# A change to a kernel

A Trainium2 kernel in raw Bass. Each change is traced through the code before it is run; then its result is given, and at the end why.

## The inputs

From the reference program:

~~~python
D_MODEL = 1024
BATCH = 1
SEQ = 2048
DEPTH = 1
HEAD_DIM = 64
N_HEADS_A = 8
N_HEADS_B = 8
WIDTH_A = N_HEADS_A * HEAD_DIM
WIDTH_B = N_HEADS_B * HEAD_DIM
MIX_WIDTH = WIDTH_A + WIDTH_B
IN_SIZES = (WIDTH_A, WIDTH_A, WIDTH_A, WIDTH_B, WIDTH_B, WIDTH_B, MIX_WIDTH)
IN_COLS = sum(IN_SIZES)
DILATED_CONFIGS = ((128, 1), (512, 4), (2048, 16))
BLK = 128
N_BUCKETS = 32
MAX_DISTANCE = 2048
LN_EPS = 1e-5
DEEPNORM_ALPHA = (2.0 * DEPTH) ** 0.25
DEEPNORM_BETA = (8.0 * DEPTH) ** -0.25
kernel_name = "hybrid_dilated_stickbreaking_deepnorm"
_drawn_inputs = setup_inputs
def setup_inputs(seed: int = 0) -> dict:
    key = jax.random.key(seed)
    ks = jax.random.split(key, 10)
    x = jax.random.normal(ks[0], (BATCH, SEQ, D_MODEL), jnp.float32)
    ln0_g = 1.0 + 0.02 * jax.random.normal(ks[1], (D_MODEL,), jnp.float32)
    ln0_b = 0.02 * jax.random.normal(ks[2], (D_MODEL,), jnp.float32)
    col_scale = np.ones((IN_COLS,), np.float32)
    offs = np.concatenate([[0], np.cumsum(IN_SIZES)])
    col_scale[offs[2]:offs[3]] = DEEPNORM_BETA
    col_scale[offs[5]:offs[6]] = DEEPNORM_BETA
    w_in = (jax.random.normal(ks[3], (DEPTH, D_MODEL, IN_COLS), jnp.float32)
            * (D_MODEL ** -0.5) * jnp.asarray(col_scale))
    w_out = (jax.random.normal(ks[4], (DEPTH, MIX_WIDTH, D_MODEL), jnp.float32)
             * (MIX_WIDTH ** -0.5) * DEEPNORM_BETA)
    b_out = 0.02 * jax.random.normal(ks[5], (DEPTH, D_MODEL), jnp.float32)
    ln_g = 1.0 + 0.02 * jax.random.normal(ks[6], (DEPTH, D_MODEL), jnp.float32)
    ln_b = 0.02 * jax.random.normal(ks[7], (DEPTH, D_MODEL), jnp.float32)
    rel_bias = 0.5 * jax.random.normal(ks[8], (N_BUCKETS, N_HEADS_A), jnp.float32)
    return {"x": x, "ln0_g": ln0_g, "ln0_b": ln0_b, "w_in": w_in, "w_out": w_out,
            "b_out": b_out, "ln_g": ln_g, "ln_b": ln_b, "rel_bias": rel_bias}
def setup_inputs(seed=0):
    import zlib
    import numpy as np
    out = dict(_drawn_inputs(seed))
    spreads = {}
    factors = {'ln0_b': 2.73, 'b_out': 3.228, 'ln_g': 2.74, 'ln_b': 2.868, 'rel_bias': 8.0}
    for name, (base, spread) in spreads.items():
        noise = np.random.default_rng([zlib.crc32(name.encode()), seed]).standard_normal(out[name].shape)
        drawn = base * np.exp(spread * noise) if base else spread * noise
        out[name] = __import__('jax').numpy.asarray(drawn.astype(out[name].dtype))
    for name, factor in factors.items():
        out[name] = (out[name] * factor).astype(out[name].dtype)
    return out
~~~

## The kernel

This version passes the check below. Parts that the changes do not touch are left out, as marked.

~~~python
from contextlib import ExitStack
import numpy as np
import concourse.bass as bass
from concourse import mybir
F32 = mybir.dt.float32
F32R = mybir.dt.float32r
ALU = mybir.AluOpType
ACT = mybir.ActivationFunctionType
T = 2048
D = 1024
DH = 64
HEADS = 8
# ... lines 13 to 15 left out
P = 128
KD = D // P
TB = T // P
CH = 512
NCH = T // CH
QB = CH // P
# ... lines 22 to 62 left out
class Memory:
# ... lines 64 to 66 left out
    def sb(self, name, shape, dtype=F32):
        return self.stack.enter_context(self.nc.sbuf_tensor(name, shape, dtype))
    def ps(self, name, shape=(P, CH)):
        return self.stack.enter_context(self.nc.psum_tensor(name, list(shape), F32))
    def ring(self, name, n, shape, dtype=F32):
        return [self.sb(f"{name}{i}", shape, dtype) for i in range(n)]
    def banks(self, name, n):
        return [self.ps(f"{name}{i}") for i in range(n)]
    def sems(self, name, n):
        return [self.sem(f"{name}{i}") for i in range(n)]
    def sem(self, name):
        self.semaphores.append(self.stack.enter_context(self.nc.semaphore(name)))
        return self.semaphores[-1]
SEGMENTS = (("qk", 3 * WIDTH, 2 * WIDTH, 8), ("vb", 5 * WIDTH, 0, 4), ("va", 2 * WIDTH, 0, 4),
            ("gate", GATE_COL + WIDTH, WIDTH, 4), ("qk", 0, 0, 8), ("gate", GATE_COL, 0, 4))
TILES = [(kind, row + P * j, j) for kind, _, row, tiles in SEGMENTS for j in range(tiles)]
W_TILES = 20
A_TILES = len(TILES) - W_TILES
HALF = KD // 2
PASSES = 2
LEAD = 4
PAIRS = (W_TILES - LEAD) // 2
PRODUCTS = 7
RING = 9
SUMS = 7
# ... lines 92 to 98 stand in the diff
    BANK = (0, 1, 2, 3, 0, 1, 3)
    T2_, T1_, T3_, T4_ = range(4)
# ... lines 101 to 117 stand in the diff
        if kind in ("vb", "va"):
            V_INDEX[n] = len(V_INDEX)
    V_RESULTS = list(V_INDEX)
# ... lines 121 to 126 stand in the diff
        return PER_PASS * p + LEAD * chunk + t
    def led(p, s, t):
        return p * (STEPS * LEAD + PRODUCTS * PAIRS) + s * LEAD + t + 1
    def made(p, i, r):
        return p * (STEPS * LEAD + PRODUCTS * PAIRS) + STEPS * LEAD + PRODUCTS * i + r + 1
# ... lines 132 to 139 left out
        elif i in VALUE_PAIRS:
# ... lines 141 to 147 left out
    def block_split(p, i, r):
        return p * (LEAD + PRODUCTS * PAIRS) + LEAD + PRODUCTS * i + SPLIT_ORDER.index(r) + 1
    def slot_of(p, e):
        return (p * (2 * LEAD + PRODUCTS * PAIRS) + e) % RING
    def emptied(p, e):
        e -= RING
        if e < 0:
            if p == 0:
                return 0
            p, e = p - 1, e + 2 * LEAD + PRODUCTS * PAIRS
        if e < 2 * LEAD:
# ... lines 159 to 173 stand in the diff
        g_col = m.sb("g_col", [P, KD])
# ... lines 175 to 185 stand in the diff
        F, p1, tin = spare[:5], spare[5], spare[6:]
        x_loaded = m.sems("x_loaded", 2 * QB)
# ... lines 188 to 191 left out
        xh_done, tp_done = m.sem("xh_done"), m.sem("tp_done")
        shift_step, shift_done, x_first_done = m.sem("shift_step"), m.sem("shift_done"), m.sem("x_first_done")
# ... lines 194 to 200 stand in the diff
        first_done, second_done = m.sem("first_done"), m.sem("second_done")
# ... lines 202 to 208 stand in the diff
            s = slot_of(p, e) * HALF
            return slice(s, s + HALF)
        def f_tile(p, i, c):
            return F[{C11: 0, C21: 1 + i % 2, C12: 3, C22: 4}[c]]
        def source(n):
            p, rest = divmod(n, PER_PASS)
            if rest < 2 * LEAD:
                chunk, t = divmod(rest, LEAD)
# ... lines 217 to 219 left out
        def values_ready(n):
            p, rest = divmod(n, PER_PASS)
            i, c = divmod(rest - 2 * LEAD, 4)
            return sum_done, summed(p, i, WHOLE[c])
        def toe_row(c):
# ... lines 225 to 237 stand in the diff
            elif kind == "gate":
# ... lines 239 to 245 stand in the diff
                            va_d[1][j, :, ch, :].rearrange("(b p) x -> p b x", p=P),
                            va_d[2][j, cols, :].rearrange("(b p) x -> p b x", p=P)):
                    sp.dma_start(dst, src).then_inc(done, 16)
        def close(sp, c):
# ... lines 250 to 265 stand in the diff
        def _(sp):
            def load_x(n):
# ... lines 268 to 279 stand in the diff
            for t in range(LEAD):
                load_lead(t)
            for n in range(QB):
                load_x(QB + n)
            sp.wait_ge(rb_set, 2)
            sp.dma_start(rb[0:N_BUCKETS, :], rel_bias).then_inc(rb_loaded, 16)
            for p in range(PASSES):
                if p > 0:
                    sp.wait_ge(second_done, result(p - 1, PAIRS - 1, C22) + 1)
# ... lines 289 to 325 stand in the diff
                            return
                if p + 1 < PASSES:
                    for c in (C12, C21, C22):
                        store(sp, result(p, PAIRS - 1, c))
        @block.gpsimd
        def _(pool):
            def root(n):
                chunk, m = divmod(n, QB)
# ... lines 334 to 336 left out
                if chunk % 2 == 0:
                    if chunk > 0 and m == 0:
                        pool.wait_ge(x_first_done, QB * (chunk // 2))
                    pool.tensor_scalar(shift[:, m:m + 1], mv[:, n, 0:1], -1.0, None, ALU.mult).then_inc(shift_step, 1)
# ... lines 341 to 369 left out
        def _(pe):
            def transposes(p, s):
                chunk, k = 2 * p + s // KD, K_OF[s]
# ... lines 373 to 395 left out
            def lead(p, s):
                chunk, k = s // KD, K_OF[s]
# ... lines 398 to 418 left out
            def product(p, i, r):
# ... lines 420 to 432 left out
                last.then_inc(used, 1)
            def transpose_values(n):
                v = V_INDEX[n]
                if KIND[n] == "vb":
                    pe.wait_ge(tin_done, V_VB.index(n) + 1)
                    src = tin[V_VB.index(n) % 2]
                else:
# ... lines 440 to 447 stand in the diff
                    pe.wait_ge(second_done, early(n // PER_PASS, 1, LEAD - 1) + 1)
                for b in range(QB):
                    last = pe.transpose(vtp[v % V_SLOTS][:, b * P:(b + 1) * P], src[:, b * P:(b + 1) * P], ident[:])
                last.then_inc(vtp_done, 1)
            V_VB = [n for n in V_RESULTS if KIND[n] == "vb"]
            pe.wait_ge(ident_step, 2)
            for p in range(PASSES):
# ... lines 455 to 457 left out
                for s in range(STEPS):
                    lead(p, s)
                    if s + T_SLOTS < STEPS:
                        transposes(p, s + T_SLOTS)
                for i in range(PAIRS):
                    for r in range(PRODUCTS):
                        product(p, i, r)
                        if r == 4 and i in VALUE_PAIRS:
# ... lines 466 to 476 stand in the diff
        def _(act):
# ... lines 478 to 480 left out
            def high_lead(p, t):
                act.wait_ge(lead_loaded[t], 16 * (p + 1))
                if p > 0:
                    act.wait_ge(used, emptied(p, 2 * t + 1))
                s = slot_of(p, 2 * t) * HALF
# ... lines 486 to 492 stand in the diff
                    src = sums[r].rearrange("p (k c) -> p k c", k=HALF)
                if p > 0 or i > 0 or r != A11:
                    act.wait_ge(used, emptied(p, 2 * LEAD + PRODUCTS * i + r))
                act.activation(w_hi[:, w_block(p, 2 * LEAD + PRODUCTS * i + r), :], src, ACT.Copy).then_inc(w_hi_done, 1)
            def produce(p, s):
                chunk, k = s // KD, K_OF[s]
                act.wait_ge(tp_done, STEPS * p + s + 1)
                if p > 0 and s == 0:
                    act.wait_ge(h_stored, 16 * H_PIECES)
                    act.wait_ge(used, made(p - 1, PAIRS - 1, S1))
                if p > 0 and s == HALF:
                    act.wait_ge(used, made(p - 1, PAIRS - 1, PRODUCTS - 1))
                whole = full[(k < HALF) == (chunk == 1)][:, k, :]
                act.activation(whole, tp[s % T_SLOTS][:], ACT.Identity,
                               scale=g_col[:, k:k + 1], bias=b_col[:, k:k + 1]).then_inc(full_done, 1)
                act.wait_ge(full_done, STEPS * p + s + 1)
                act.activation(h_hi[chunk][:, k, :], whole, ACT.Copy).then_inc(hi_done, 1)
            def high_t(p, j, which):
# ... lines 511 to 515 left out
                act.activation(h_hi[tile][:, k + j, :], full[tile - 2][:, k + j, :], ACT.Copy).then_inc(t_hi_done, 1)
            def copy_p1(p, i):
                act.wait_ge(used, made(p, i, 0))
                if i > 0:
                    act.wait_ge(sum_done, summed(p, i - 1, U2))
# ... lines 521 to 542 stand in the diff
                    act.activation(hi, src, ACT.Sigmoid).then_inc(first_done, 1)
            def norm_first(n):
                m = n % QB
                act.wait_ge(shift_done, QB * (n // (2 * QB)) + m + 1)
                act.activation(x_even[m][:], x_even[m][:], ACT.Identity, scale=rstd[:, n:n + 1], bias=shift[:, m:m + 1]) \
                    .then_inc(x_first_done, 1)
# ... lines 549 to 552 left out
            for p in range(PASSES):
# ... lines 554 to 575 left out
                for i in range(PAIRS):
                    for r in range(PRODUCTS):
# ... lines 578 to 600 left out
                        else:
                            if r == 0:
                                high_block(p, i, S4)
                                high_block(p, i, S2)
                            if r == 1:
                                high_block(p, i, S1)
# ... lines 607 to 624 stand in the diff
                                               scale=1.0 / SCALE).then_inc(toe_out, 1)
                        if p + 1 < PASSES and i == PAIRS - 1 and r == 6:
                            produce(p + 1, 0)
                            produce(p + 1, 1)
            first(result(PASSES - 1, PAIRS - 1, C21))
        @block.vector
        def _(dve):
            V_VB = [n for n in V_RESULTS if KIND[n] == "vb"]
            def moments(n):
                dve.wait_ge(x_loaded[n % (2 * QB)], 16 * (n // (2 * QB) + 1))
                for half in range(2):
                    last = dve.bn_stats(stats[n % 2][:, 6 * half:6 * half + 6],
                                        x_tile(n)[:, half * CH:(half + 1) * CH])
                last.then_inc(stats_done, 1)
                dve.wait_ge(stats_done, n + 1)
                dve.bn_aggr(mv[:, n, :], stats[n % 2][:]).then_inc(mv_done, 1)
# ... lines 641 to 649 left out
            def low_block(p, i, r):
                dve.wait_ge(w_hi_done, block_split(p, i, r))
                if r in (A11, A12, A22):
                    src = raw[r == A22][:, 0:HALF, :] if r == A11 else raw[r == A22][:, HALF:KD, :]
                else:
                    src = sums[r].rearrange("p (k c) -> p k c", k=HALF)
                s = w_block(p, 2 * LEAD + PRODUCTS * i + r)
                dve.tensor_tensor(w_lo[:, s, :], src, w_hi[:, s, :].bitcast(F32), ALU.subtract).then_inc(w_split, 1)
            def low_h(p, s):
                chunk, k = s // KD, K_OF[s]
# ... lines 660 to 680 left out
            def weigh(p, i, which):
                n = 4 * (PAIRS * p + i)
# ... lines 683 to 689 stand in the diff
                elif which == S1:
                    dve.wait_ge(s_done, n + 1)
                    dve.tensor_tensor(sums[S1], a21, a22, ALU.add).then_inc(s_done, 1)
                elif which == S2:
                    dve.wait_ge(s_done, n + 2)
                    dve.tensor_tensor(sums[S2], sums[S1], a11, ALU.subtract).then_inc(s_done, 1)
                else:
                    dve.wait_ge(s_done, n + 3)
                    dve.tensor_tensor(sums[S4], a12, sums[S2], ALU.subtract).then_inc(s_done, 1)
# ... lines 699 to 735 left out
            def second(n):
                kind = KIND[n]
                dve.wait_ge(first_done, n + 1)
# ... lines 739 to 753 stand in the diff
                else:
                    last = dve.tensor_tensor(lo, src, hi, ALU.mult)
                last.then_inc(second_done, 1)
# ... lines 757 to 759 left out
            for p in range(PASSES):
# ... lines 761 to 800 left out
                for i in range(PAIRS):
                    last_of_pass = p + 1 < PASSES and i == PAIRS - 1
                    for r in range(PRODUCTS):
# ... lines 804 to 807 left out
                        if r == 4:
# ... lines 809 to 816 stand in the diff
                            combine(p, i, SUM12)
                        if i == 0:
                            if r == 0:
                                low_block(p, 0, A12)
# ... lines 821 to 838 left out
                            if r == 4:
                                low_t(p, 2, T3_)
                                low_t(p, 3, T3_)
                                low_block(p, 0, S3)
# ... lines 843 to 848 stand in the diff
                        else:
                            if r == 0:
# ... lines 851 to 853 left out
                                low_block(p, i, S4)
                                low_block(p, i, S2)
                            if r == 1:
                                low_block(p, i, S1)
# ... lines 858 to 876 stand in the diff
                            differences(result(p, i - 1, (C12, C21, C22)[r]))
                        if PAIR_KIND[i] == "vb" and r == 3:
# ... lines 879 to 884 stand in the diff
            combine(PASSES - 1, PAIRS - 1, SUM21)
# ... lines 886 to 892 stand in the diff
        self.last_first, self.last_second = last_first, last_second
        self.weights_split = weights_split
        self.used, self.made = used, made
        self.sums, self.vend_stored, self.stores = sums, vend_stored, stores
# ... lines 897 to 901 left out
class HeadTiles:
    QK_LOADS = 5
    FIRST_LOADS = NCH * QK_LOADS
    def __init__(self, nc, stack, h_hi, h_lo, h_last):
        m = Memory(nc, stack)
        hi, lo = h_hi[:].rearrange("p k c -> p (k c)"), h_lo[:].rearrange("p k c -> p (k c)")
        last = h_last[:].rearrange("p k c -> p (k c)")
# ... lines 909 to 917 left out
        for tiles, name in ((self.k_both, "k_both"), (self.q_hi2, "q_hi2"), (self.q_lo0, "q_lo0")):
# ... lines 919 to 930 left out
        for dst, src in pairs:
# ... lines 932 to 934 left out
    def load_qk(self, sp, qk_hi_d, qk_lo_d, head, par, loaded, cols=slice(0, T)):
# ... lines 936 to 946 left out
def stick_phase(nc, block, front, heads, a_stored, y_stored, h_hi, h_lo, w_tiles, h_d, qk_hi_d, qk_lo_d, gate_d, dv_d, vend_d,
# ... lines 948 to 950 left out
    STEPS = len(UNITS) * QB
# ... lines 952 to 954 left out
    W_SLOTS, Z_SLOTS, T_SLOTS, PART_SLOTS, Q_SLOTS = 12, 2, 2, 4, 3
# ... lines 956 to 959 left out
    FIRST = KD * 3
    H_PIECES = 4
# ... lines 962 to 967 left out
    def deal():
# ... lines 969 to 977 left out
        done, out = 0.227 * FIRST, []
# ... lines 979 to 986 left out
    def a_group(a):
        kind, row, _ = TILES[W_TILES + a % A_TILES]
# ... lines 989 to 992 left out
    with ExitStack() as stack:
# ... lines 994 to 1011 left out
        for slot in range(Q_SLOTS):
# ... lines 1013 to 1015 left out
        st = m.ring("st_a", 2, [P, 2 * CH])
# ... lines 1017 to 1039 left out
        def store_a(sp, a):
            kind, row, ch = a_group(a)
            cols = slice(ch * CH, (ch + 1) * CH)
            sp.wait_ge(a_second, a + 1)
            hi, lo = st[a % 2][:, 0:CH], st[a % 2][:, CH:2 * CH]
# ... lines 1045 to 1053 left out
        def _(sp):
# ... lines 1055 to 1063 left out
            def load_q(n):
                if n >= Q_SLOTS:
                    sp.wait_ge(z_done, LAST[n - Q_SLOTS] + 1)
                h, g = divmod(n, NCH)
                row, cols = Q_ROW + h * DH, slice(g * CH, (g + 1) * CH)
                for dst, src in ((q_hi2[n % Q_SLOTS][0:DH, :], qk_hi_d), (q_hi2[n % Q_SLOTS][DH:P, :], qk_hi_d),
                                 (q_lo0[n % Q_SLOTS][0:DH, :], qk_lo_d)):
                    sp.dma_start(dst.bitcast(F32), src[row:row + DH, cols]).then_inc(q_loaded[n % Q_SLOTS], 16)
# ... lines 1072 to 1087 left out
            def load_h(ch, piece):
                sp.wait_ge(a_done, A_TILES * (ch - 1))
                part, piece = divmod(piece, H_PIECES)
                ks = slice(piece * KD // H_PIECES, (piece + 1) * KD // H_PIECES)
                tile = (h_hi, h_lo)[part][ch % 2]
                sp.dma_start(tile[:, ks, :].bitcast(F32), h_d[ch - 2, part, :, ks, :]).then_inc(h_loaded[ch % 2], 16)
# ... lines 1094 to 1101 left out
                heads.load_bias(sp, toe_d, 0, 0)
            later = {}
# ... lines 1104 to 1110 stand in the diff
            for c in range(NCH):
                plan(10 + 6 * c, load_k, 1, c)
                plan(13 + 6 * c, load_dv, 1, c)
# ... lines 1114 to 1136 left out
            sp.wait_ge(front.used, front.made(PASSES - 1, last - 1, PRODUCTS - 1))
            load_k(0, 0)
            load_k(0, 1)
            sp.wait_ge(*front.weights_split)
            load_wa(0)
            load_wa(1)
            sp.wait_ge(front.used, front.made(PASSES - 1, last, 3))
# ... lines 1144 to 1154 stand in the diff
            front.settle(sp)
            sp.dma_start(ends[:], vend_d.rearrange("(h d) b -> d h b", d=DH)).then_inc(ends_loaded, 16)
# ... lines 1157 to 1163 left out
        def _(pool):
            def split_wa(a):
                pool.wait_ge(wa_loaded[a % 2], 16 * (a // 2 + 1))
                if a >= 2:
                    pool.wait_ge(a_done, a - 1)
                pool.tensor_copy(wa_hi[a % 2][:], wa_raw[a % 2][:]).then_inc(wa_hi_done, 1)
# ... lines 1170 to 1175 stand in the diff
            split_wa(1)
            pool.wait_ge(wa_split, 2)
            pool.wait_ge(front.used, front.made(PASSES - 1, PAIRS - 1, 5))
            for slot in range(Q_SLOTS):
                pool.memset(q_lo0[slot][DH:P, :].bitcast(F32), 0.0).then_inc(q_zeros_set, 1)
# ... lines 1181 to 1211 left out
        def _(pe):
# ... lines 1213 to 1250 left out
            def project(steps):
                for step in steps:
                    a, rest = divmod(step, KD * 3)
                    k, part = divmod(rest, 3)
# ... lines 1255 to 1279 left out
        def _(act):
# ... lines 1281 to 1297 left out
            def first(a):
# ... lines 1299 to 1301 left out
                hi = st[a % 2][:, 0:CH]
# ... lines 1303 to 1320 left out
        def _(dve):
# ... lines 1322 to 1349 left out
            def second(a):
                dve.wait_ge(a_first, a + 1)
                hi, lo = st[a % 2][:, 0:CH], st[a % 2][:, CH:2 * CH]
# ... lines 1353 to 1378 left out
def dilated_phase(nc, block, stick, heads, tail, w_out, qk_hi_d, qk_lo_d, gate_d, va_d, toe_d, ident, y_d):
    TURN_HEADS = 2
    PAIRS = HEADS // TURN_HEADS
    NTILE = TB
    ORDER = (2, 1, 0)
# ... lines 1384 to 1386 left out
    def make_bunches():
        out = []
        for c in ORDER:
            tiles, size = tiles_of(c), (4 if c == 2 else 2)
# ... lines 1391 to 1400 left out
    STEPS = TURN_HEADS * NB
    PER_BANK = CH // DH
# ... lines 1403 to 1408 left out
    NEG_SLOTS, SCORE_SLOTS, PART_SLOTS = 2, 4, 8
    BANKS_AFTER = [[bank for bank in range(OBANKS)
                    if bank in [bank_of(t[0], t[1]) for t in bunch if t[1] % PER_BANK == PER_BANK - 1]] for bunch, _ in BUNCHES]
    with ExitStack() as stack:
# ... lines 1413 to 1431 left out
        s_done, min_done, exp_done = m.sem("s_done"), m.sem("min_done"), m.sem("exp_done")
# ... lines 1433 to 1614 left out
        def _(act):
# ... lines 1616 to 1625 left out
            def take_out(it, par, bank, b):
                n = par * OBANKS + bank
                act.wait_ge(pv_done, PART_SLOTS + at(it, STEPS, b + 1))
                c, part = ORDER[bank // (NTILE // PER_BANK)], bank % (NTILE // PER_BANK)
# ... lines 1630 to 1763 left out
class Tail:
    K_ORDER = (4, 5, 6, 7, 0, 1, 2, 3)
    FIRST, AHEAD, RAW = 3, 2, 3
    K_AHEAD = 4
    def __init__(self, nc, stack, heads, h_hi, h_lo):
# ... lines 1769 to 1777 left out
        hi, lo = h_hi[:].rearrange("p k c -> p (k c)"), h_lo[:].rearrange("p k c -> p (k c)")
# ... lines 1779 to 1790 left out
        self.raw_loaded, self.y_loaded = m.sems("wo_raw_loaded", self.RAW), m.sem("y_ahead_loaded")
# ... lines 1792 to 1813 left out
def output_phase(nc, block, banks, tail, x, mv_all, rstd_all, y_d, w_out, ident, ln0_g, ln0_b, b_out, ln_g, ln_b, out):
    FIRST, AHEAD, RAW, K_ORDER, K_AHEAD = tail.FIRST, tail.AHEAD, tail.RAW, tail.K_ORDER, tail.K_AHEAD
# ... lines 1816 to 1821 left out
    Y_SLOTS = 2
    SPLIT_BEHIND = {n: n + FIRST + 1 for n in range(1, 5)}
    SPLIT_BEHIND.update({n: n + FIRST for n in range(6, TB - FIRST)})
    with ExitStack() as stack:
# ... lines 1826 to 1880 left out
        def _(sp):
            def load_y(n):
                if n >= FIRST + Y_SLOTS:
                    sp.wait_ge(y_split, n - FIRST - Y_SLOTS + 1)
                slot, cols = n % Y_SLOTS, slice(n * P, (n + 1) * P)
# ... lines 1886 to 1889 left out
            def load_x(n):
                if n >= FIRST:
                    sp.wait_ge(sum_done, HALVES * (n - FIRST + 1))
                sp.dma_start(base[n % FIRST], x[n * P:(n + 1) * P, :]).then_inc(x_loaded[n % FIRST], 16)
# ... lines 1894 to 2149 left out
def build(nc, x, ln0_g, ln0_b, w_tiles, w_out, b_out, ln_g, ln_b, rel_bias, onehot, mask, out):
# ... lines 2151 to 2154 left out
    va_d = [nc.dram_tensor("va1_d", [HEADS // 2, P, TB, 2 * DH], F32),
            nc.dram_tensor("va4_d", [HEADS // 2, CH, NCH, 2 * DH], F32),
            nc.dram_tensor("va16_d", [HEADS // 2, T, 2 * DH], F32)]
# ... lines 2158 to 2160 left out
    h_d = nc.dram_tensor("h_d", [2, 2, P, KD, CH], F32)
    with ExitStack() as stack:
# ... lines 2163 to 2165 left out
        stack.enter_context(nc.sbuf_tensor("gap_before_h", [P, 16], F32))
        toe_sent = Memory(nc, stack).sem("toe_sent")
        with ExitStack() as held:
            h_hi = [held.enter_context(nc.sbuf_tensor("h_hi0", [P, KD, CH], F32R))]
# ... lines 2170 to 2203 left out
    x2, w_tiles = lay_out(x, w_in)
# ... lines 2205 to 2220 left out
~~~

## The check

Each version is built for the chip and then run in the instruction-level simulator with its race detector on. The run must end, and the outputs must be finite and agree with the reference within bounds. A version can fail by a data race, a semaphore race, a deadlock, NaN or inf, wrong values, a read of memory that it has not written, or a refusal by the build. The simulator fills memory that was never written with NaN and refuses most reads of bytes that still belong to an earlier tile.

## Change 1, to the kernel above

~~~diff
--- before.py
+++ after.py
@@ -92,7 +92,7 @@
 def front_phase(nc, block, x, w_tiles, ln_g, ln_b, rel_bias, onehot, toe_d, qk_hi_d, qk_lo_d, gate_d, va_d, dv_d,
                 vend_d, h_d, toe_sent, ident, mv, rstd, h_hi, h_lo, full, lead_raw):
     STEPS = 2 * KD
-    ST_SLOTS, T_SLOTS, V_SLOTS = 2, 2, 2
+    ST_SLOTS, T_SLOTS, V_SLOTS = 3, 2, 2
     K_OF = list(range(KD)) + [k for j in range(HALF) for k in (j, HALF + j)]
     A11, A12, S4, S2, S1, S3, A22 = range(PRODUCTS)
     OPERAND = ((0, 0), (0, HALF), (1, HALF), (2, HALF), (2, 0), (3, 0), (3, HALF))
@@ -101,17 +101,18 @@
     SUM11, U2, U4, U3, SUM22, SUM12, SUM21 = range(SUMS)
     T_PLACE = ((2, HALF), (2, 0), (3, 0), (3, HALF))
     T_OF = {S2: T2_, S1: T1_, S3: T3_, A22: T4_}
+    FIRST_TILE = (4, 12, 8, 6, 14, 10, 16, 18)
     RESULTS = []
     for p in range(PASSES):
         RESULTS += [(t, 2 * p) for t in range(LEAD)] + [(t, 2 * p + 1) for t in range(LEAD)]
         for i in range(PAIRS):
-            a, b = LEAD + 2 * i, LEAD + 2 * i + 1
+            a, b = FIRST_TILE[i], FIRST_TILE[i] + 1
             RESULTS += [(a, 2 * p), (a, 2 * p + 1), (b, 2 * p), (b, 2 * p + 1)]
     KIND = [TILES[t][0] for t, _ in RESULTS]
     PER_PASS = 2 * LEAD + 4 * PAIRS
     C11, C12, C21, C22 = range(4)
     WHOLE = {C11: SUM11, C12: SUM12, C21: SUM21, C22: SUM22}
-    PAIR_KIND = [TILES[LEAD + 2 * i][0] for i in range(PAIRS)]
+    PAIR_KIND = [TILES[FIRST_TILE[i]][0] for i in range(PAIRS)]
     VALUE_PAIRS = [i for i in range(PAIRS) if PAIR_KIND[i] in ("vb", "va")]
     V_INDEX = {}
     for n, kind in enumerate(KIND):
@@ -121,6 +122,18 @@
     VB_TILES = KIND.count("vb")
     VB_LAST = max(n for n, kind in enumerate(KIND) if kind == "vb")
     STORES = {"qk": 2, "gate": 1, "vb": 1, "va": 3}
+    SLOT, EARLIER, STORED = [], [], []
+    latest = [None] * ST_SLOTS
+    for n, kind in enumerate(KIND):
+        pair = (n % PER_PASS - 2 * LEAD) // 4
+        usable = 2 if kind == "vb" or pair >= PAIRS - 2 else 3
+        slot = min(range(usable), key=lambda k: -1 if latest[k] is None else latest[k])
+        SLOT.append(slot)
+        EARLIER.append(latest[slot])
+        STORED.append(16 * STORES[kind] + (0 if latest[slot] is None else STORED[latest[slot]]))
+        latest[slot] = n
+    ALL_STORED = [STORED[n] for n in latest]
+    HALF_STORED = max(STORED[n] for n in range(PER_PASS) if SLOT[n] == 2)
     def result(p, i, c):
         return PER_PASS * p + 2 * LEAD + 4 * i + c
     def early(p, chunk, t):
@@ -159,15 +172,13 @@
             return led(p, STEPS - 1 if e % 2 else STEPS - 2, e // 2)
         i, r = divmod(e - 2 * LEAD, PRODUCTS)
         return made(p, i, r)
-    def stored_by(n):
-        return 16 * sum(STORES[KIND[i]] for i in range(n % ST_SLOTS, n + 1, ST_SLOTS))
     with ExitStack() as stack:
         m = Memory(nc, stack)
         x_even = m.ring("x_sb", QB, [P, D])
         w_hi = m.sb("w_hi", [P, RING * HALF, P], F32R)
         w_lo = m.sb("w_lo", [P, RING * HALF, P], F32R)
         x_odd = m.ring("x_odd", QB, [P, D])
-        st = m.ring("st", ST_SLOTS, [P, 2 * CH])
+        st = m.ring("st", ST_SLOTS - 1, [P, 2 * CH])
         stats = m.ring("stats", 2, [P, 12])
         neg_half = m.sb("neg_half", [P, 1])
         shift = m.sb("shift", [P, QB])
@@ -175,11 +186,12 @@
         b_col = m.sb("b_col", [P, KD])
         rb = m.sb("rb", [N_BUCKETS + 1, HEADS])
         vend = m.sb("vend", [P, 4, TB])
+        st_low = m.sb("st_low", [P, CH])
         tp = m.banks("ln_tp", T_SLOTS)
         acc = m.banks("proj", 4)
         vtp = m.banks("vtp", V_SLOTS)
         EVEN_BANKS, ODD_BANKS = (vtp[0], vtp[1], acc[0], acc[1]), (acc[2], acc[3], vtp[0], vtp[1])
-        toe_ps = (tp[0], tp[1], vtp[0])
+        toe_ps = (tp[0], tp[1], tp[0])
         raw = [x_even[t][:].rearrange("p (k c) -> p k c", k=KD) for t in range(2)]
         sums = {S1: x_even[1][:, 0:CH], S2: x_even[2][:, 0:CH], S4: x_even[2][:, CH:D], S3: x_even[3][:, 0:CH]}
         spare = [x_odd[i // 2][:, (i % 2) * CH:(i % 2 + 1) * CH] for i in range(2 * QB)]
@@ -194,7 +206,7 @@
         full_done, hi_done, lo_done = m.sem("h_full_done"), m.sem("h_hi_done"), m.sem("h_lo_done")
         t13_done, t24_done, t_hi_done, t_lo_done = m.sem("t13_done"), m.sem("t24_done"), m.sem("t_hi_done"), m.sem("t_lo_done")
         toe_mm, toe_out = m.sem("toe_mm"), m.sem("toe_out")
-        lead_loaded, raw_loaded, s_done = m.sems("lead_loaded", LEAD), m.sem("raw_loaded"), m.sem("s_done")
+        lead_loaded, raw_loaded, s_done = m.sems("lead_loaded", LEAD), m.sems("raw_loaded", 2), m.sem("s_done")
         w_hi_done, w_split = m.sem("w_hi_done"), m.sem("w_split")
         used, p1_copied, sum_done = m.sem("used"), m.sem("p1_copied"), m.sem("front_sum_done")
         h_stored = m.sem("h_stored")
@@ -202,7 +214,9 @@
         tin_done, vtp_done = m.sem("tin_done"), m.sem("vtp_done")
         vend_done, vend_stored = m.sem("vend_done"), m.sem("vend_stored")
         st_stored = m.sems("st_stored", ST_SLOTS)
-        H_PIECES = 8
+        H_PIECES, H_STEP = 16, HALF // 2
+        H_TURN = {(0, 3): (1, 0), (0, 5): (1, H_STEP), (2, 3): (1, HALF), (3, 3): (1, HALF + H_STEP),
+                  (4, 1): (0, 0), (5, 3): (0, H_STEP), (6, 1): (0, HALF), (6, 4): (0, HALF + H_STEP)}
         def x_tile(n):
             return (x_even, x_odd)[n // QB % 2][n % QB]
         def w_block(p, e):
@@ -225,13 +239,17 @@
             return lead_raw[c // 2].rearrange("p k c -> p (k c)")[0:N_BUCKETS + 1, CH * (c % 2):CH * (c % 2) + TOE]
         def toe_result(c):
             return lead_raw[2 + c // 2].rearrange("p k c -> p (k c)")[0:HEADS, CH * (c % 2):CH * (c % 2) + TOE]
+        def st_hi(n):
+            return st[SLOT[n]][:, 0:CH] if SLOT[n] < 2 else x_even[3][:, CH:D]
+        def st_lo(n):
+            return st[SLOT[n]][:, CH:2 * CH] if SLOT[n] < 2 else st_low[:]
         def store(sp, n):
             t, ch = RESULTS[n]
             kind, row, j = TILES[t]
             cols = slice(ch * CH, (ch + 1) * CH)
             sp.wait_ge(second_done, n + 1)
-            done = st_stored[n % ST_SLOTS]
-            hi, lo = st[n % ST_SLOTS][:, 0:CH], st[n % ST_SLOTS][:, CH:2 * CH]
+            done = st_stored[SLOT[n]]
+            hi, lo = st_hi(n), st_lo(n)
             if kind == "qk":
                 sp.dma_start(qk_hi_d[row:row + P, cols], hi).then_inc(done, 16)
                 sp.dma_start(qk_lo_d[row:row + P, cols], lo).then_inc(done, 16)
@@ -239,7 +257,7 @@
                 sp.dma_start(gate_d[row:row + P, cols], lo).then_inc(done, 16)
             elif kind == "vb":
                 sp.dma_start(dv_d[cols, 2 * j:2 * j + 2, :].rearrange("(b p) h x -> p b (h x)", p=P),
-                             st[n % ST_SLOTS][:].rearrange("p (b y) -> p b y", b=QB)).then_inc(done, 16)
+                             st[SLOT[n]][:].rearrange("p (b y) -> p b y", b=QB)).then_inc(done, 16)
             else:
                 src = hi.rearrange("p (b x) -> p b x", b=QB)
                 for dst in (va_d[0][j, :, ch * QB:(ch + 1) * QB, :],
@@ -250,16 +268,15 @@
             store(sp, result(PASSES - 1, PAIRS - 1, c))
         def last_first(act):
             n = result(PASSES - 1, PAIRS - 1, C22)
-            act.wait_ge(st_stored[n % ST_SLOTS], stored_by(n - ST_SLOTS))
-            act.activation(st[n % ST_SLOTS][:, 0:CH], f_tile(PASSES - 1, PAIRS - 1, C22), ACT.Sigmoid).then_inc(first_done, 1)
+            act.wait_ge(st_stored[SLOT[n]], STORED[EARLIER[n]])
+            act.activation(st_hi(n), f_tile(PASSES - 1, PAIRS - 1, C22), ACT.Sigmoid).then_inc(first_done, 1)
         def last_second(dve):
             n = result(PASSES - 1, PAIRS - 1, C22)
             dve.wait_ge(first_done, n + 1)
-            dve.tensor_tensor(st[n % ST_SLOTS][:, CH:2 * CH], f_tile(PASSES - 1, PAIRS - 1, C22), st[n % ST_SLOTS][:, 0:CH],
-                              ALU.mult).then_inc(second_done, 1)
+            dve.tensor_tensor(st_lo(n), f_tile(PASSES - 1, PAIRS - 1, C22), st_hi(n), ALU.mult).then_inc(second_done, 1)
         def settle(sp):
             for slot in range(ST_SLOTS):
-                sp.wait_ge(st_stored[slot], stored_by(len(RESULTS) - ST_SLOTS + slot))
+                sp.wait_ge(st_stored[slot], ALL_STORED[slot])
             sp.wait_ge(vend_stored, 16)
             sp.wait_ge(h_stored, 16 * H_PIECES)
         @block.sync
@@ -268,12 +285,11 @@
                 sp.dma_start(x_tile(n)[:], x[n * P:(n + 1) * P, :]).then_inc(x_loaded[n % (2 * QB)], 16)
             def load_lead(t):
                 sp.dma_start(lead_raw[t], w_tiles[t]).then_inc(lead_loaded[t], 16)
-            def load_raw(i):
-                for t in range(2):
-                    sp.dma_start(raw[t], w_tiles[LEAD + 2 * i + t]).then_inc(raw_loaded, 16)
+            def load_raw(i, t):
+                sp.dma_start(raw[t], w_tiles[FIRST_TILE[i] + t]).then_inc(raw_loaded[t], 16)
             def store_h(chunk, k):
                 for part, tiles in enumerate((h_hi, h_lo)):
-                    sp.dma_start(h_d[chunk, part, :, k:k + HALF, :], tiles[chunk][:, k:k + HALF, :].bitcast(F32)) \
+                    sp.dma_start(h_d[chunk, part, :, k:k + H_STEP, :], tiles[chunk][:, k:k + H_STEP, :].bitcast(F32)) \
                         .then_inc(h_stored, 16)
             for n in range(QB):
                 load_x(n)
@@ -289,37 +305,48 @@
                     for n in range(QB):
                         load_x(QB * (2 * p + 1) + n)
                 sp.wait_ge(tp_done, STEPS * p + KD)
-                load_raw(0)
+                load_raw(0, 0)
+                load_raw(0, 1)
                 for t in range(LEAD):
                     store(sp, early(p, 0, t))
                 for i in range(PAIRS):
                     for r in range(PRODUCTS):
                         if i == 0 and r in (1, 2, 4, 6):
                             store(sp, early(p, 1, (1, 2, 4, 6).index(r)))
+                        if i < 2 and r == 1:
+                            sp.wait_ge(s_done, 4 * (PAIRS * p + i + 1))
+                            sp.wait_ge(w_split, block_split(p, i, A12))
+                            load_raw(i + 1, 0)
                         if r == (4 if i == 0 else 2) and i + 1 < PAIRS:
-                            sp.wait_ge(s_done, 4 * (PAIRS * p + i + 1))
                             sp.wait_ge(w_split, block_split(p, i, A22))
-                            load_raw(i + 1)
+                            load_raw(i + 1, 1)
+                        if r == 6 and 0 < i and i + 2 < PAIRS:
+                            sp.wait_ge(s_done, 4 * (PAIRS * p + i + 2))
+                            sp.wait_ge(w_split, block_split(p, i + 1, A12))
+                            load_raw(i + 2, 0)
                         for done, c in TURN.get((i, r - 1) if r else (i - 1, PRODUCTS - 1), ()):
                             store(sp, result(p, done, c))
                         if p == 0:
-                            if i == 0 and r == 5:
-                                store_h(1, 0)
-                            if i in (2, 3, 4) and r == 1:
-                                store_h(*((1, HALF), (0, 0), (0, HALF))[i - 2])
-                            if i == 1 and r == 3:
-                                sp.wait_ge(h_stored, 16 * 2)
+                            if (i, r) in H_TURN:
+                                store_h(*H_TURN[i, r])
+                            if i == 3 and r == 1:
+                                sp.wait_ge(h_stored, 16 * 4)
                                 for c in range(3):
                                     sp.dma_start(toe_row(c), onehot[:, c * TOE:(c + 1) * TOE]).then_inc(toe_loaded, 16)
                             if i == PAIRS - 2 and r == 3:
                                 sp.wait_ge(toe_sent, 16 * 3)
                                 for t in range(LEAD):
                                     load_lead(t)
+                            if i == PAIRS - 1 and r == 0:
+                                sp.wait_ge(s_done, 4 * PAIRS)
+                                sp.wait_ge(w_split, block_split(0, PAIRS - 1, A12))
+                                load_x(2 * QB)
                             if i == PAIRS - 1 and r == 2:
                                 sp.wait_ge(w_split, block_split(0, PAIRS - 1, S3))
-                                for n in range(QB):
+                                sp.wait_ge(st_stored[2], HALF_STORED)
+                                for n in range(1, QB):
                                     load_x(2 * QB + n)
-                        elif i == VALUE_PAIRS[2] and r == 5:
+                        elif i == PAIRS - 2 and r == 5:
                             sp.wait_ge(vend_done, VB_TILES)
                             sp.dma_start(vend_d.rearrange("(j p) b -> p j b", p=P), vend[:]).then_inc(vend_stored, 16)
                         if p + 1 == PASSES and i == PAIRS - 1 and r == 3:
@@ -440,8 +467,6 @@
                     p, rest = divmod(n, PER_PASS)
                     pe.wait_ge(*values_ready(n))
                     src = f_tile(p, *divmod(rest - 2 * LEAD, 4))
-                if v == 0:
-                    pe.wait_ge(toe_out, 3)
                 if v >= V_SLOTS:
                     pe.wait_ge(second_done, V_RESULTS[v - V_SLOTS] + 1)
                 if n == result(n // PER_PASS, VALUE_PAIRS[0], C11):
@@ -466,11 +491,13 @@
                             transpose_values(result(p, i, C11))
                         if i - 1 in VALUE_PAIRS and r in (1, 2, 3):
                             transpose_values(result(p, i - 1, (C12, C21, C22)[r - 1]))
-                        if p == 0 and i == 1 and r == 5:
+                        if p == 0 and i == 3 and r == 5:
                             pe.wait_ge(toe_loaded, 16 * 3)
                             pe.wait_ge(rb_loaded, 16)
-                            pe.wait_ge(second_done, early(0, 1, 2) + 1)
+                            pe.wait_ge(full_done, STEPS)
                             for c in range(3):
+                                if c == 2:
+                                    pe.wait_ge(toe_out, 1)
                                 pe.matmul(toe_ps[c][0:HEADS, 0:TOE], rb[:], toe_row(c), start=True, stop=True) \
                                     .then_inc(toe_mm, 1)
         @block.scalar
@@ -486,7 +513,7 @@
                 act.activation(w_hi[:, s:s + KD, :], lead_raw[t], ACT.Copy).then_inc(w_hi_done, 1)
             def high_block(p, i, r):
                 if r in (A11, A12, A22):
-                    act.wait_ge(raw_loaded, 32 * (PAIRS * p + i + 1))
+                    act.wait_ge(raw_loaded[r == A22], 16 * (PAIRS * p + i + 1))
                     src = raw[r == A22][:, 0:HALF, :] if r == A11 else raw[r == A22][:, HALF:KD, :]
                 else:
                     act.wait_ge(s_done, 4 * (PAIRS * p + i) + SUM_ORDER.index(r) + 1)
@@ -521,22 +548,22 @@
                 act.activation(p1, acc[0][:], ACT.Copy).then_inc(p1_copied, 1)
             def first(n):
                 kind = KIND[n]
-                if n >= ST_SLOTS:
-                    act.wait_ge(st_stored[n % ST_SLOTS], stored_by(n - ST_SLOTS))
+                if EARLIER[n] is not None:
+                    act.wait_ge(st_stored[SLOT[n]], STORED[EARLIER[n]])
                 if kind in ("vb", "va"):
                     v = V_INDEX[n]
                     act.wait_ge(vtp_done, v + 1)
                     if kind == "va":
-                        act.activation(st[n % ST_SLOTS][:, 0:CH // 2], vtp[v % V_SLOTS][:, 0:CH // 2], ACT.Copy) \
+                        act.activation(st_hi(n)[:, 0:CH // 2], vtp[v % V_SLOTS][:, 0:CH // 2], ACT.Copy) \
                             .then_inc(first_done, 1)
                         return
-                    dst = st[n % ST_SLOTS][:].bitcast(F32R).rearrange("p (q x) -> p q x", x=2 * DH)
+                    dst = st[SLOT[n]][:].bitcast(F32R).rearrange("p (q x) -> p q x", x=2 * DH)
                     src = vtp[v % V_SLOTS][:].rearrange("p (q d) -> p q d", d=DH)
                     act.activation(dst[:, :, 0:DH], src, ACT.Copy).then_inc(first_done, 1)
                     return
                 src, ready = source(n)
                 act.wait_ge(*ready)
-                hi = st[n % ST_SLOTS][:, 0:CH]
+                hi = st_hi(n)
                 if kind == "qk":
                     act.activation(hi.bitcast(F32R), src, ACT.Copy).then_inc(first_done, 1)
                 else:
@@ -607,18 +634,21 @@
                                 high_block(p, i, A22)
                             if r == (2 if p + 1 == PASSES or i + 1 < PAIRS else 1):
                                 high_block(p, i, S3)
-                        if i + 1 < PAIRS and r == (6 if i == 0 else 5):
+                        if i + 1 < PAIRS and r == (5 if i == 0 else 2):
                             high_block(p, i + 1, A11)
+                        if i + 1 < PAIRS and r == (6 if i == 0 else 3):
                             high_block(p, i + 1, A12)
                         if p + 1 < PASSES and i == PAIRS - 1:
                             if r in (2, 3, 5, 6):
                                 high_lead(p + 1, (2, 3, 5, 6).index(r))
                             if r in (4, 5):
-                                norm_first(QB * 2 * (p + 1) + 2 * (r - 4))
-                                norm_first(QB * 2 * (p + 1) + 2 * (r - 4) + 1)
+                                norm_first(QB * 2 * (p + 1) + r - 4)
+                            if r == 6:
+                                norm_first(QB * 2 * (p + 1) + 2)
+                                norm_first(QB * 2 * (p + 1) + 3)
                         for done, c in TURN.get((i, r), ()):
                             first(result(p, done, c))
-                        if p == 0 and i == 1 and r == 6:
+                        if p == 0 and i == 3 and r == 6:
                             act.wait_ge(toe_mm, 3)
                             for c in range(3):
                                 act.activation(toe_result(c), toe_ps[c][0:HEADS, 0:TOE], ACT.Copy,
@@ -683,7 +713,8 @@
                 a11, a12 = x_even[0][:, 0:CH], x_even[0][:, CH:D]
                 a21, a22 = x_even[1][:, 0:CH], x_even[1][:, CH:D]
                 if which == S3:
-                    dve.wait_ge(raw_loaded, 32 * (PAIRS * p + i + 1))
+                    for t in range(2):
+                        dve.wait_ge(raw_loaded[t], 16 * (PAIRS * p + i + 1))
                     if i > 0:
                         dve.wait_ge(w_split, block_split(p, i - 1, S3))
                     dve.tensor_tensor(sums[S3], a11, a21, ALU.subtract).then_inc(s_done, 1)
@@ -739,15 +770,15 @@
                 if kind in ("vb", "va"):
                     v = V_INDEX[n]
                     if kind == "va":
-                        dve.tensor_copy(st[n % ST_SLOTS][:, CH // 2:CH], vtp[v % V_SLOTS][:, CH // 2:CH]) \
+                        dve.tensor_copy(st_hi(n)[:, CH // 2:CH], vtp[v % V_SLOTS][:, CH // 2:CH]) \
                             .then_inc(second_done, 1)
                         return
-                    dst = st[n % ST_SLOTS][:].rearrange("p (q x) -> p q x", x=2 * DH)
+                    dst = st[SLOT[n]][:].rearrange("p (q x) -> p q x", x=2 * DH)
                     src = vtp[v % V_SLOTS][:].rearrange("p (q d) -> p q d", d=DH)
                     dve.tensor_tensor(dst[:, :, DH:2 * DH].bitcast(F32R), src, dst[:, :, 0:DH],
                                       ALU.subtract).then_inc(second_done, 1)
                     return
-                hi, lo = st[n % ST_SLOTS][:, 0:CH], st[n % ST_SLOTS][:, CH:2 * CH]
+                hi, lo = st_hi(n), st_lo(n)
                 src, _ = source(n)
                 if kind == "qk":
                     last = dve.tensor_tensor(lo.bitcast(F32R), src, hi, ALU.subtract)
@@ -809,8 +840,6 @@
                             combine(p, i, U2)
                         if r == 5:
                             combine(p, i, U4)
-                        if r == 6 and i == 0:
-                            low_block(p, 1, A11)
                         if r == 6:
                             combine(p, i, U3)
                             combine(p, i, SUM22)
@@ -843,6 +872,7 @@
                             if r == 5:
                                 for j in range(HALF):
                                     low_t(p, j, T4_)
+                                low_block(p, 1, A11)
                                 second(early(p, 1, 3))
                             if r == 6:
                                 low_block(p, 1, A12)
@@ -858,19 +888,16 @@
                                 low_block(p, i, A22)
                             if r == (1 if last_of_pass else 2):
                                 low_block(p, i, S3)
+                            if i + 1 < PAIRS and r == 2:
+                                low_block(p, i + 1, A11)
                             if i + 1 < PAIRS and r == 3:
-                                weigh(p, i + 1, S3)
-                                weigh(p, i + 1, S1)
-                            if i + 1 < PAIRS and r == 4:
-                                weigh(p, i + 1, S2)
-                                weigh(p, i + 1, S4)
-                            if i + 1 < PAIRS and r == 5:
-                                low_block(p, i + 1, A11)
                                 low_block(p, i + 1, A12)
                         if last_of_pass:
                             if r in (3, 4):
-                                moments(QB * 2 * (p + 1) + 2 * (r - 3))
-                                moments(QB * 2 * (p + 1) + 2 * (r - 3) + 1)
+                                moments(QB * 2 * (p + 1) + r - 3)
+                            if r == 5:
+                                moments(QB * 2 * (p + 1) + 2)
+                                moments(QB * 2 * (p + 1) + 3)
                             if r in (2, 3, 5, 6):
                                 low_lead(p + 1, (2, 3, 5, 6).index(r))
                         if i - 1 >= 0 and PAIR_KIND[i - 1] == "vb" and r in (0, 1, 2):
@@ -879,6 +906,12 @@
                             differences(result(p, i, C11))
                         for done, c in TURN.get((i, r), ()):
                             second(result(p, done, c))
+                        if 0 < i and i + 1 < PAIRS and r == 4:
+                            weigh(p, i + 1, S3)
+                            weigh(p, i + 1, S1)
+                        if 0 < i and i + 1 < PAIRS and r == 5:
+                            weigh(p, i + 1, S2)
+                            weigh(p, i + 1, S4)
                         if last_of_pass and r == 6:
                             low_h(p + 1, 0)
                             low_h(p + 1, 1)
@@ -886,7 +919,7 @@
             second(result(PASSES - 1, PAIRS - 1, C21))
         return FrontEnd(m.semaphores, close, settle, last_first, last_second, (w_split, PASSES * (LEAD + PRODUCTS * PAIRS)), used,
                         made, (sum_done, SUMS * PASSES * PAIRS), (vend_stored, 16),
-                        [(st_stored[slot], stored_by(len(RESULTS) - ST_SLOTS + slot)) for slot in range(ST_SLOTS)])
+                        [(st_stored[slot], ALL_STORED[slot]) for slot in range(ST_SLOTS)])
 class FrontEnd:
     def __init__(self, spent, close, settle, last_first, last_second, weights_split, used, made, sums, vend_stored, stores):
         self.spent, self.close, self.settle = spent, close, settle
@@ -1104,7 +1137,6 @@
             def plan(s, what, *args):
                 later.setdefault(s, []).append((what, args))
             plan(2, load_dv, 0, 1)
-            plan(4, load_q, 2)
             plan(6, load_k, 0, 3)
             plan(6, load_dv, 0, 2)
             plan(8, load_dv, 0, 3)
@@ -1144,11 +1176,14 @@
             load_q(0)
             front.close(sp, 0)
             sp.wait_ge(*front.vend_stored)
+            sp.wait_ge(*front.stores[2])
             sp.dma_start(ones_above[:], mask).then_inc(mask_loaded, 16)
             load_k(0, 2)
             sp.wait_ge(front.used, front.made(PASSES - 1, last, 5))
             load_q(1)
             front.close(sp, 1)
+            sp.wait_ge(front.used, front.made(PASSES - 1, last, 6))
+            load_q(2)
             front.close(sp, 2)
             load_wa(2)
             front.close(sp, 3)
@@ -1170,6 +1205,7 @@
                 pool.wait_ge(wa_hi_done, a + 1)
                 pool.tensor_tensor(wa_lo[a % 2][:], wa_raw[a % 2][:], wa_hi[a % 2][:].bitcast(F32),
                                    ALU.subtract).then_inc(wa_split, 1)
+            pool.wait_ge(*front.stores[2])
             pool.wait_ge(*front.weights_split)
             split_wa(0)
             pool.wait_ge(front.used, front.made(PASSES - 1, PAIRS - 1, 4))
~~~

### Trace

1. Hunks in order.
- `ST_SLOTS` 2→3: three `st_stored` semaphores.
- `FIRST_TILE` permutes the pair tiles in `RESULTS`, `PAIR_KIND`, `load_raw`.
- `SLOT/EARLIER/STORED/ALL_STORED/HALF_STORED` replace `stored_by`.
- `st` keeps two tiles; new `st_low` [128,512]; slot 2 is `x_even[3][:, CH:D]` plus `st_low`.
- `toe_ps[2]`: `vtp[0]`→`tp[0]`.
- `raw_loaded` becomes two semaphores; `H_PIECES` 16, `H_TURN`.
- `store`, `last_first`, `last_second`, `first`, `second` use `st_hi/st_lo`.
- SP: `load_raw(i, t)` split and moved; `store_h`, toe loads, `load_x`, vend store moved.
- PE: `toe_out` wait of `transpose_values` removed; toe matmuls to i=3 with new waits.
- ACT: `high_block` A11/A12 earlier, `norm_first` respaced, toe copies to i=3.
- DVE: `low_block` A11/A12 earlier, `weigh` later, `moments` respaced.
- Stick phase: `load_q(2)` moved, two waits on `stores[2]`.

2. Pair kinds. TILES: 0-7 qk, 8-11 vb, 12-15 va, 16-19 gate. PAIRS=8, PER_PASS=40. New kinds for i=0..7: qk, va, vb, qk, va, vb, gate, gate. VALUE_PAIRS=[1,2,4,5]. The last vb pair is 5; its C12..C22 `differences` run at i=6, r=0..2. The vend store at i=6, r=5 waits `vend_done >= VB_TILES`, which DVE reaches without it. How `TURN` is built from the kinds is left out (lines 132-147).

3. Slots. n=0..7 give pair=(n-8)//4 negative, usable=3: slots 0,1,2,0,1,2,0,1. Pair 0 (n=8..11): 2,0,1,2. Pair 1 (12..15): 0,1,2,0. Pair 2 vb (16..19), usable 2: 1,0,1,0. Pair 3 (20..23): 2,1,0,2. Pair 4 (24..27): 1,0,2,1. Pairs 5-7 use slots 0/1 only. The last slot-2 result of pass 0 is n=26; vb never indexes `st[2]`. `STORED` accumulates per slot, and `first(n)` waits for the full count of `EARLIER[n]` before writing, so one result per semaphore is in flight. HALF_STORED=STORED[26].

4. Slot 2 aliases `x_even[3][:, CH:D]`. Is x row-block 3 still being read when `first(2)` writes? Lead result 2 (chunk 0, t=2) needs the lead products through s=KD-1, which follow `produce`, which waits `tp_done` for all chunk-0 transposes of `x_even`. For pass 1, n=40,41,42: latest slots are (38 or 39, 39 or 38, 26), so n=40 takes slot 2; it is again a chunk-0 lead result, after the transposes of chunk 2. `sums[S3]` uses `x_even[3][:, 0:CH]`, disjoint. The reload `load_x(11)` is preceded by `sp.wait_ge(st_stored[2], HALF_STORED)`; store(26) is issued around i=5. Closed.

5. `load_x(8)` into `x_even[0]` (raw[0]) at i=7, r=0 waits `s_done >= 32` (all `weigh` reads of a11/a12 in pass 0) and `w_split` for A12 of pair 7 (DVE read, itself after ACT's read through `w_hi_done`). `weigh(0,7,·)` runs at i=6, r=4,5. Closed.

6. `load_raw(·,0)` counts: pair 0 at start, pair 1 at (0,1), pair 2 at (1,1), pair i+2 at (i,6) for i=1..5 would give pair 3 at (1,6) up to pair 7 at (5,6). Eight per pass, in order, matching `16*(PAIRS*p+i+1)`. At (1,6): waits `s_done >= 12` (weigh of pair 2, DVE at (1,4),(1,5)) and A12 of pair 2 (DVE at (1,3)). The `weigh` of pair 2 needs raw[1] of pair 2, issued at SP (1,2), earlier in the queue. `load_raw(i+1,1)` dropped the `s_done` wait: for i<2 it stands at (i,1), for i≥2 at (i-1,6) with 4*(i+1). `sums[S1]` lives in raw[1]; its readers `low_block(S1)` precede A22 on DVE. Closed.

7. Cycle question for ACT `high_block(p,2,A11)` at (1,2): needs raw[0] of pair 2, issued at SP (1,1) after `s_done >= 8` and A12 of pair 1 (DVE (0,6)). Where pair 1's `weigh` runs is in the left-out lines. For i≥2 the load is at (i-1,6), ahead. At (0,5) ACT does A11 of pair 1, DVE `low_block(p,1,A11)` at (0,5): matched.

8. Ring and counts. `emptied(e)` is `made` of e-9. A11 of pair i+1 is element 7(i+1), waits product 7i-2, that is (i-1,5); A12 waits (i-1,6). Both are past at (i,2),(i,3). `block_split` uses `SPLIT_ORDER`, left out; the visible order per engine is A11, A12 (previous trip), S4, S2, S1, A22, S3. At (i,2) `high_block(p,i,S3)` and `low_block(p,i,S3)` still precede A11 of i+1. For i=0, S3 is at r=4 on DVE, A11 at r=5. The sequence of increments is unchanged.

9. `weigh(p,i+1,S3)` at (i,4) writes `sums[S3]` after `w_split` S3 of pair i. S2/S4 at (i,5): previous readers were `low_block` at (i,0) on DVE, covered by that same wait since S3 is later in the count. `high_block(i+1,S4)` at (i+1,0) waits `s_done`. `a11` is still intact, since raw[0] reloads only after `s_done`.

10. `store_h`. H_TURN has 8 entries × 2 DMAs = 16 = H_PIECES; k covers 0,2,4,6 with step 2 for both chunks. Question: is `h_hi[1]/h_lo[1][:, 0:2]` written before the store at (0,3)? The old first store stood at (0,5). SP has by then waited `w_split` A12 of pair 0 (DVE (0,0), after all `low_h`), and `second_done` of early results. If `low_t/high_t` write `h[tile]` with tile 2,3 by T_PLACE, chunks 0,1 are untouched. Ordered.

11. Semaphore question: `sp.wait_ge(h_stored, 16*4)` at (3,1). Issued before it: (0,3), (0,5), (2,3): six DMAs, total 96. The next is at (3,3). A wait for 64 needs the increments of four DMAs. The Trainium skill, "DMA: Bandwidth & Descriptors", states that with several DMAs on one semaphore a later DMA's early increments can fill the count, and completion is not FIFO per issuing engine. The old wait: 32 at (1,3), with only `store_h(1,0)`, two DMAs, issued, and the next at (2,1): a full count. The new 64 was sized for (0,3),(0,5), but (2,3) comes before (3,1) in loop order, and no wait on `h_stored` lies between those stores. So 64 is less than the 96 issued. If `lead_raw` overlays the chunk-1 tiles (allocation left out), the toe loads would need the stores of those bytes to be complete; the wait itself comes first.

12. Toe matmuls. c=0→tp[0], c=1→tp[1], after `full_done >= 16` (ACT's last read of `tp`). c=2 rewrites tp[0] after `toe_out >= 1`. ACT, however, opens with `act.wait_ge(toe_mm, 3)` before any copy, and `toe_out` is incremented only by those copies. PE: c=0,1 make `toe_mm`=2, then waits `toe_out >= 1`. ACT waits `toe_mm >= 3`. The diff prints that line unchanged, and `.then_inc(toe_out, 1)` closes the copy in the loop under it. Neither can proceed: a certain deadlock at p=0, i=3, r=5/6.

13. Order. PE waits `toe_loaded >= 48` before those matmuls, and the toe loads are issued after the wait of step 11. The wait of step 11 is therefore passed strictly before the deadlock forms.

14. Stick phase changes lie beyond both: `load_q(2)` has n<Q_SLOTS and waits made(1,7,6); the `stores[2]` waits use ALL_STORED[2], reachable. `st_low` adds 2 KiB per partition; the total cannot be formed.

15. Weighing. Two candidates. The `h_stored >= 64` wait with six DMAs issued is met first in time; it is reported only if the detector treats the partial count as ambiguous, which holds because no SP wait on `h_stored` orders the third pair of stores after the first two. Stores from (0,3),(0,5) will in practice have landed long before. The deadlock of step 12 is certain on every schedule and needs no detector judgement. The certain fault ranks higher: the forecast is a deadlock between PE's `toe_out` wait and ACT's `toe_mm` wait, with the semaphore race as the alternative.

Verdict before the run: it deadlocks (chance of passing: 2 in 100).

### Result

The version deadlocked.

~~~text
DeadlockException: Deadlock detected!
simulate(): machine quiescent with 12 timeline(s) still parked — deadlock:
  Core 0: PE waits for ACT, ACT waits for PE.
  The program has branches, so an instruction said to be still to come may never run.
  Core 0: PE is stuck at I-1253 (Matmult, kernel.py:501): toe_out (Sem131) is 0 and must be >= 1. ACT I-3189 (Activation, kernel.py:654) would add 1, but ACT is stuck at it; 2 more instructions would add to it.
  Core 0: ACT is stuck at I-3189 (Activation, kernel.py:654): toe_mm (Sem130) is 2 and must be >= 3. PE I-1253 (Matmult, kernel.py:501) would add 1, but PE is stuck at it.
  Core 0: DVE is stuck at I-4191 (EventSemaphore, just before kernel.py:751): used (Sem141) is 91 and must be >= 92. PE I-1267 (Matmult, kernel.py:459) would add 1, but comes 13 instructions after I-1253, where PE is stuck; 148 more instructions would add to it.
  Core 0: PL is stuck at I-457 (DMACopy, kernel.py:392): toe_out (Sem131) is 0 and must be >= 3. ACT I-3189 (Activation, kernel.py:654) would add 1, but ACT is stuck at it; 2 more instructions would add to it.
  Core 0: SP is stuck at I-173 (DMACopy, kernel.py:289): w_split (Sem140) is 34 and must be >= 38. DVE
~~~

## Trying a fix

Step 12 holds: PE I-1253 needs `toe_out` 1 and holds back the third `toe_mm`, while ACT I-3189 needs 3 with 2 present. ACT must wait per copy, keeping `tp[0]`'s reuse ordered. Step 11's partial `h_stored` count, 64 of six DMAs' 96, likely needs completing too.

~~~diff
--- before.py
+++ after.py
@@ -331,5 +331,5 @@
                                 store_h(*H_TURN[i, r])
                             if i == 3 and r == 1:
-                                sp.wait_ge(h_stored, 16 * 4)
+                                sp.wait_ge(h_stored, 16 * 6)
                                 for c in range(3):
                                     sp.dma_start(toe_row(c), onehot[:, c * TOE:(c + 1) * TOE]).then_inc(toe_loaded, 16)
@@ -650,6 +650,6 @@
                             first(result(p, done, c))
                         if p == 0 and i == 3 and r == 6:
-                            act.wait_ge(toe_mm, 3)
                             for c in range(3):
+                                act.wait_ge(toe_mm, c + 1)
                                 act.activation(toe_result(c), toe_ps[c][0:HEADS, 0:TOE], ACT.Copy,
                                                scale=1.0 / SCALE).then_inc(toe_out, 1)
~~~

With `toe_mm` at 1, ACT copies `tp[0]` and raises `toe_out`, so PE can issue the third matmul; the increments on each semaphore stay in engine order. ACT already reached this point without PE's next product. Waiting for 96 counts every `h_d` store issued, and the next follows the wait. The remaining risk is a fault later in pass 0, pass 1 or the stick phase, resting on left-out lines such as `TURN`; a pass is more likely than not. Chance of passing: 77 in 100.

The patched version passed the check.

The pass confirms that the per-copy `toe_mm` wait cures the deadlock, and the bank reuse stays guarded; the patched version was not run on a chip. The `16 * 6` hunk was not tested alone. "Needs completing too" is therefore not shown by the run; that hunk makes the toe loads wait for the third pair of stores as well. Pointing `toe_ps[2]` at a third free bank would not break the cycle by itself; PE's `toe_out` wait would have to go too, which the third bank would make safe (not run). The forecast leans on left-out lines such as `TURN`.

## Why change 1 failed

The deciding rule comes from the code's counts: each of the two waits can be met only by an instruction that stands behind the other wait. The same ACT wait was safe in the earlier kernel because `toe_ps` named three separate banks and PE ran all three matmuls without waiting for a copy.

A chip would hang too (not run): the Trainium skill, "Debugging Trainium Hangs", lists unsatisfiable semaphore waits as a cause of hangs.

The trace in hindsight. Step 12 decided it, with the right pair and counts.

Step 15 goes too far in "treats the partial count as ambiguous, which holds": the failing run got past that wait, since PE had already passed its `toe_loaded` wait, and its message names no semaphore race. The count of step 11 is right (six DMAs, 96 issued, wait for 64). The patched version waits for all six, so its pass says nothing about the smaller count. On a chip the DMA rule cited in step 11 stands for DMAs that are in flight together on one semaphore (not run).

The slots of step 3 and the loads of step 6 recount correctly. Steps 2, 4, 7, 8, 10 and 14 rested partly on left-out lines (`TURN`, `SPLIT_ORDER`, pair 1's `weigh`, `low_t`, `last`).

To carry over. When a change makes two results share one buffer (here two matmul results in one PSUM bank) and adds a producer wait for the consumer's read, reread the consumer's existing wait. If it asks for the whole batch before its first copy, list both engines' waits and increments in program order and test whether each count can be reached.
